# A change to a kernel

A Trainium2 kernel in raw Bass. Each change is traced through the code before it is run; then its result is given, and at the end why.

## The inputs

From the reference program:

~~~python
D_MODEL = 2048
BATCH = 1
SEQ = 512
DEPTH = 1
DEC_BATCH = 8
DEC_SEQ = 1
PAST_LEN = 256
PAGE_SIZE = 128
HEAD_DIM = 128
N_HEADS = D_MODEL // 256
N_KV = N_HEADS // 4
GQA_R = N_HEADS // N_KV
D_NSA = N_HEADS * HEAD_DIM
D_GM = D_MODEL // 2
SGU_GROUPS = D_GM // 128
SGU_GW = D_GM // SGU_GROUPS
CHUNK = 128
CMP_LEN = 32
CMP_STRIDE = 16
SEL_LEN = 64
N_SEL = 16
WINDOW = 512
N_BUCKETS = 32
MAX_DIST = 128
D_FF = 4 * D_MODEL
QBLOCK = 128
EPS = 1e-6
NEG = -1e30
FORCE = 1e6
N_IN = 2 * D_GM + D_NSA + 3 * 2 * N_KV * HEAD_DIM + 3 * N_HEADS + 2 * D_MODEL
kernel_name = 'hybrid_gmlp_nsa_decode_step'
_drawn_inputs = setup_inputs
def setup_inputs(seed: int = 0) -> dict:
    key = jax.random.key(seed)
    ks = jax.random.split(key, 32)
    n_pages = PAST_LEN // PAGE_SIZE
    n_pool = (5 * DEC_BATCH * n_pages) // 4
    win_buf = min(WINDOW, PAST_LEN)
    nrm = lambda k, shape, scale: jax.random.normal(k, shape, jnp.float32) * scale
    gain = lambda k, shape: 1.0 + 0.02 * jax.random.normal(k, shape, jnp.float32)
    page_table = jax.random.permutation(ks[0], n_pool)[:DEC_BATCH * n_pages]
    page_table = page_table.reshape(DEC_BATCH, n_pages).astype(jnp.int32)
    return {
        'x_prompt': nrm(ks[1], (BATCH, SEQ, D_MODEL), 1.0),
        'x_sample': nrm(ks[2], (DEC_BATCH, DEC_SEQ, D_MODEL), 1.0),
        'cache_cmp_kv': nrm(ks[3], (DEPTH, n_pool, PAGE_SIZE, 2, N_KV, HEAD_DIM), 1.0),
        'cache_sel_kv': nrm(ks[4], (DEPTH, n_pool, PAGE_SIZE, 2, N_KV, HEAD_DIM), 1.0),
        'state_win_kv': nrm(ks[5], (DEPTH, DEC_BATCH, win_buf, 2, N_KV, HEAD_DIM), 1.0),
        'page_table': page_table,
        'rel_bias': nrm(ks[6], (N_BUCKETS, N_HEADS), 0.5),
        'g_mix_norm': gain(ks[7], (DEPTH, D_MODEL)),
        'w_in': nrm(ks[8], (DEPTH, D_MODEL, N_IN), D_MODEL ** -0.5),
        'g_sgu': gain(ks[9], (DEPTH, D_GM)),
        'w_sgu': nrm(ks[10], (DEPTH, SGU_GROUPS, CHUNK, CHUNK), 0.5 * CHUNK ** -0.5),
        'b_sgu': 1.0 + nrm(ks[11], (DEPTH, SGU_GROUPS, CHUNK), 0.1),
        'g_q': gain(ks[12], (DEPTH, HEAD_DIM)),
        'g_k': gain(ks[13], (DEPTH, 3, HEAD_DIM)),
        'pos_cmp_k': nrm(ks[14], (DEPTH, CMP_LEN, HEAD_DIM), 0.1),
        'w_cmp_k': nrm(ks[15], (DEPTH, CMP_LEN, HEAD_DIM, HEAD_DIM), (CMP_LEN * HEAD_DIM) ** -0.5),
        'pos_cmp_v': nrm(ks[16], (DEPTH, CMP_LEN, HEAD_DIM), 0.1),
        'w_cmp_v': nrm(ks[17], (DEPTH, CMP_LEN, HEAD_DIM, HEAD_DIM), (CMP_LEN * HEAD_DIM) ** -0.5),
        'w_proj_gmlp': nrm(ks[18], (DEPTH, D_GM, D_MODEL), D_GM ** -0.5),
        'w_proj_nsa': nrm(ks[19], (DEPTH, D_NSA, D_MODEL), D_NSA ** -0.5),
        'w_out': nrm(ks[20], (DEPTH, D_MODEL, D_MODEL), D_MODEL ** -0.5),
        'g_mlp_norm': gain(ks[21], (DEPTH, D_MODEL)),
        'w_up': nrm(ks[22], (DEPTH, D_MODEL, D_FF), D_MODEL ** -0.5),
        'w_down': nrm(ks[23], (DEPTH, D_FF, D_MODEL), D_FF ** -0.5),
    }
def setup_inputs(seed=0):
    import zlib
    import numpy as np
    out = dict(_drawn_inputs(seed))
    spreads = {}
    factors = {'g_mix_norm': 2.73,
     'g_sgu': 2.832,
     'g_q': 8.0,
     'g_k': 8.0,
     'pos_cmp_k': 8.0,
     'g_mlp_norm': 3.158}
    for name, (base, spread) in spreads.items():
        noise = np.random.default_rng([zlib.crc32(name.encode()), seed]).standard_normal(out[name].shape)
        drawn = base * np.exp(spread * noise) if base else spread * noise
        out[name] = jnp.asarray(drawn.astype(out[name].dtype))
    for name, factor in factors.items():
        out[name] = (out[name] * factor).astype(out[name].dtype)
    return out
~~~

## The kernel

This version passes the check below. Parts that the changes do not touch are left out, as marked.

~~~python
from contextlib import ExitStack, contextmanager
import numpy as np
import concourse.bass as bass
from concourse import mybir
F32 = mybir.dt.float32
F32R = mybir.dt.float32r
I32 = mybir.dt.int32
ALU = mybir.AluOpType
ACT = mybir.ActivationFunctionType
P = 128
D_MODEL, SEQ, DEC, PAST, PAGE = 2048, 512, 8, 256, 128
HD, NH, NKV, REP = 128, 8, 2, 4
D_GM, GRP, D_FF = 1024, 8, 8192
CMP_LEN, STRIDE = 32, 16
# ... lines 15 to 18 left out
TOK = SEQ + DEC
HT = TOK // 2
KT = D_MODEL // P
CH = 4
CK = KT // CH
CW = CK * P
# ... lines 25 to 27 left out
U_CMP, U_KV, U_Q, U_VU, U_GATE = 0, 4, 12, 20, 36
# ... lines 29 to 72 left out
class Part:
# ... lines 74 to 98 left out
    def previous(self, steps=1):
# ... lines 100 to 107 left out
    def last_free(self, k):
# ... lines 109 to 111 left out
            return base_of(self.g, 1) + free_of(self.g)[same[-1]]
        if whole(self.g, 0):
            return None
        g = 0 if whole(self.g, 1) else self.g - 1
# ... lines 116 to 123 stand in the diff
W_PROMPT = (SEQ - CMP_LEN) // STRIDE + 1
W_SAMPLE = (PAST - CMP_LEN) // STRIDE + 1
W_USED = W_ALL
CJ = 8
# ... lines 128 to 131 left out
def seen(i):
    return (P * (i + 1) - CMP_LEN) // STRIDE + 1
class Steps:
    def __init__(self, eng, sem):
        self.eng, self.sem, self.n, self.local = eng, sem, 0, 0
    def did(self, ins):
        ins.then_inc(self.sem, 1)
        self.local += 1
        self.n = self.n + 1
        self.eng.wait_ge(self.sem, self.n)
# ... lines 142 to 150 left out
def build(nc, t):
    with ExitStack() as ctx:
        def sem(name):
            return ctx.enter_context(nc.semaphore(name))
        def dram(name, shape):
            return nc.dram_tensor(name, shape, F32).ap()
        base = nc.sbuf_base + (-nc.sbuf_base) % 64
        top = [base]
        def at(name, shape, offset, dt=F32):
            assert offset % 32 == 0, name
            size = 4 * int(np.prod(shape[1:]))
            assert offset + size <= nc.sbuf_usable_end, (name, offset + size - nc.sbuf_usable_end)
            return nc.alloc_sbuf_tensor_at(name, shape, dt, offset=offset)
# ... lines 164 to 168 left out
        w_raw = new("w_raw", [P, 4, 2 * CW])
        w_hi = new("w_hi", [P, CH, CW], F32R)
        w_lo = new("w_lo", [P, CH, CW], F32R)
        f0 = top[0]
        ones = new("ones", [P, P])
# ... lines 174 to 176 left out
        ident = new("ident", [P, P])
# ... lines 178 to 183 left out
        a_hi = new("a_hi", [P, KT, TOK], F32R)
        a_lo = new("a_lo", [P, KT, TOK], F32R)
# ... lines 186 to 213 left out
        gates = new("gates", [P, NCH + 1, N_GATE])
        r1 = top[0]
        kv_t = new("kv_t", [P, 4, STRIDE, W_ALL + 2])
# ... lines 217 to 223 stand in the diff
        ks_t = at("ks_t", [P, NKV, PAST + 4], r1b)
        kw_t = at("kw_t", [P, NKV, PAST + 4], r1b + 2080)
        sp = at("sp", [NH, 3, PAST + 4], r1b + 4160)
        p_s = at("p_s", [P, SEQ], r1b)
        p_w = at("p_w", [P, SEQ], r1b + 2048)
# ... lines 229 to 240 left out
        pt_sel = at("pt_sel", [P, NCH, P], r2 + 8192)
        pt_win = at("pt_win", [P, NCH, P], r2 + 10240)
        pt_cmp = at("pt_cmp", [P, P], r2 + 12288)
# ... lines 244 to 249 stand in the diff
        g_t = at("g_t", [2 * N_GATE, TOK], r2 + 8192 + 5120)
        v_g = at("v_g", [P, TOK], r3)
        vr_g = new("vr_g", [P, NCH, P])
        toep = new("toep", [P, SEQ])
        q_h = new("q_h", [P, SEQ])
# ... lines 255 to 264 left out
        b_hi = at("b_hi", [P, KT, TOK], o1, F32R)
        b_lo = at("b_lo", [P, KT, TOK], o1 + 4 * KT * TOK, F32R)
        o2 = o1 + 8 * KT * TOK
# ... lines 268 to 281 left out
        w_hi2 = at("w_hi2", [P, 2, CW], f0 + 4 * TOK, F32R)
        w_sum = at("w_sum", [P, BW], f0 + 4 * TOK + 4 * BW)
        w_lo2 = at("w_lo2", [P, 2, CW], f0 + 4 * TOK + 8 * BW, F32R)
        assert f0 + 4 * TOK + 8 * BW == f2 - 8 * TOK - 32
        w_lo_first = at("w_lo_first", [P, 2, CW], o3 + 4 * A_HALF + 16 + 16 * TOK, F32R)
# ... lines 287 to 292 left out
        mm = nc.alloc_psum_tensor("mm", [P, 4, 512], F32)
        aux = nc.alloc_psum_tensor("aux", [P, 4, 512], F32)
        rel_d = dram("rel_d", [NH, NREL])
        toep_d = dram("toep_d", [NH, P, SEQ])
        gate_d = dram("gate_d", [DEC, N_GATE])
        merge_d = dram("merge_d", [2 * MB, P, TOK])
        raw_loaded = [sem(f"raw_loaded{n}") for n in range(4)]
        hi_split = sem("hi_split")
        lo_split = sem("lo_split")
        chunk_done = sem("chunk_done")
        mm_read = sem("mm_read")
        a_ready = sem("a_ready")
        b_ready = sem("b_ready")
# ... lines 306 to 314 stand in the diff
        first_read = sem("first_read")
        squared = sem("squared")
        summed = sem("summed")
        norm_base = sem("norm_base")
        last_squared, x2_added = sem("last_squared"), sem("x2_added")
        norm_guess = sem("norm_guess")
        z_made = mm_read
        z_read = sem("z_read")
        z_stored = [sem(f"z_stored{n}") for n in range(2)]
        z_copied = sem("z_copied")
# ... lines 325 to 380 left out
        def carry(eng):
            if eng is nc.vector:
                eng.memset(small[:, 170:171], 0.0)
            else:
                eng.tensor_tensor(small[:, 171:172], ones[:, 0:1], ones[:, 0:1], ALU.mult)
# ... lines 386 to 389 left out
        def straight(n):
            return (n // 2, n % 2)
        def raw(u, c):
            return w_raw[:, 2 * u[1] + c // 2, (c % 2) * CW:(c % 2 + 1) * CW]
# ... lines 394 to 405 left out
        def source(p, k):
            if p.up:
                return fold(w_sum[:, :] if k in (2, 5) else w_raw[:, p.slots[(0, 1, None, 2, 0, None, 3)[k]], :])
            if k == 1:
                return w_sum[:, (p.q % 2) * CW:(p.q % 2 + 1) * CW]
            return fold(w_raw[:, p.slots[0 if k == 2 else 1], :])
# ... lines 412 to 436 left out
        N_NORM_K, N_NORM_C, N_NORM_V, N_NORM_X2 = 1, 9, 14, 15
        def n_norm_q(h):
            return 5 + h + (1 if h >= NH // 2 else 0)
# ... lines 440 to 452 stand in the diff
                              ).then_inc(raw_loaded[n], 16)
            with sp_.Fori(2, UNITS // 2) as i:
                for n in range(4):
                    sp_.wait_ge(lo_split, 8 * i - 8 + 2 * n + 2)
                    sp_.dma_start(w_raw[:, n, :], t["w"][2 * i + n // 2, :, (n % 2) * 2 * CW:(n % 2 + 1) * 2 * CW]
                                  ).then_inc(raw_loaded[n], 16)
            def load(src, n):
                sp_.dma_start(w_raw[:, n, :], src).then_inc(ff_loaded[n], 16)
            p = Part(0, U0)
            for n in range(4):
                sp_.wait_ge(lo_split, 4 * (UNITS - 2) + 2 * n + 2)
# ... lines 464 to 468 left out
            def freed_by_up(p, k):
                if k == 1:
                    sp_.wait_ge(ff_sum, p.sums + 4)
                else:
                    sp_.wait_ge(ff_lo, p.e + (4, None, 5, 7)[k])
                return p.slots[(2, 1, 0, 3)[k]]
            def freed_by_down(p, k):
                sp_.wait_ge(ff_lo, p.e + 3 + k)
# ... lines 477 to 497 left out
            with sp_.Fori(2, NG - 1) as g:
# ... lines 499 to 504 left out
            for n in (2, 3):
                sp_.wait_ge(y_added[n], 32 * (NG - 1))
            sp_.dma_start(y_old[:, :, :, :, :].rearrange("p m t h c -> p (m t) (h c)"),
# ... lines 508 to 510 left out
            sp_.wait_ge(ff_read, Part(NG, D3).read + 2)
            sp_.dma_start(out[1][:, :, HT:TOK], y[:, :, 1, 1, :]).then_inc(last_stored, 16)
            sp_.wait_ge(ff_read, Part(NG, D3).read + 3)
            sp_.dma_start(out[0], y[:, :, 0, :, :].rearrange("p m h c -> p m (h c)")).then_inc(last_stored, 16)
            sp_.wait_ge(y_last, 2)
            sp_.dma_start(out[1][:, 1, 0:HT], y[:, 1, 1, 0, :]).then_inc(last_stored, 16)
            sp_.wait_ge(last_stored, 64)
        @block.tensor
        def _(pe):
            def unit(u, ah, al, ready, need, hooks=(), before=None, projections=False,
# ... lines 521 to 524 left out
                for c in range(CH):
# ... lines 526 to 538 left out
                    final = c % 2 == 1 if projections else c == CH - 1
                    for k in range(CK):
                        kt = CK * c + k
                        wh, wl = w_hi[:, c, k * P:(k + 1) * P], w_lo[:, c, k * P:(k + 1) * P]
                        for w, a, part in ((wh, ah, 0), (wh, al, 1), (wl, ah, 2)):
                            for h in range(2):
                                last = pe.matmul(mm[:, 2 * v + h, 0:HT], w, a[:, kt, h * HT:(h + 1) * HT],
                                                 start=first and k == 0 and part == 0,
                                                 stop=final and k == CK - 1 and part == 2)
                        if k == CK - 1:
# ... lines 549 to 553 left out
            def norm_sum(n, src=None, made=None, banks=0):
                src = sq if src is None else src
                pe.wait_ge(*(made or (squared, n)))
                pe.wait_ge(norm_base, n)
                for h in range(2):
                    last = pe.matmul(aux[:, banks + h, 0:HT], ones[:, :], src[:, h * HT:(h + 1) * HT],
                                     start=True, stop=True)
                last.then_inc(summed, 1)
            def turn_v(j):
                def go():
                    pe.wait_ge(z_made, U_KV + 2 * j + 2)
                    pe.wait_ge(v_row_made, j)
                    pe.wait_ge(page_read, 4 * j + 4)
                    for k in range(NCH):
                        last = pe.transpose(aux[:, 2, k * P:(k + 1) * P], z[:, 1, k * P:(k + 1) * P], ident[:, :])
                    last.then_inc(v_turned, 1)
                return go
            def turn_pages(b):
                def go():
# ... lines 573 to 576 left out
                    for g in range(NPG):
                        for q in range(4):
                            last = pe.transpose(aux[:, 2 + g, q * P:(q + 1) * P],
                                                pages[:, p, g, q * P:(q + 1) * P], ident[:, :])
                        last.then_inc(page_turned, 1)
                return go
            x_need = lambda c: CK * (c + 1)
# ... lines 584 to 588 left out
            def x_sum():
                pe.wait_ge(x_added, 1)
                for h in range(2):
                    last = pe.matmul(aux[:, h, 0:HT], ones[:, :], x_two[:, 0, h * HT:(h + 1) * HT],
# ... lines 593 to 601 stand in the diff
                    for k in range(CK):
                        kt = CK * c + k
                        if u == 0:
                            pe.wait_ge(a_ready, kt + 1)
                        wh, wl = w_hi[:, n % CH, k * P:(k + 1) * P], w_lo[:, n % CH, k * P:(k + 1) * P]
                        for w, a, part in ((wh, a_hi, 0), (wh, a_lo, 1), (wl, a_hi, 2)):
                            for h in range(2):
                                last = pe.matmul(mm[:, 2 * u + h, 0:HT], w, a[:, kt, h * HT:(h + 1) * HT],
                                                 start=kt == 0 and part == 0, stop=kt == KT - 1 and part == 2)
                    last.then_inc(chunk_done, 1)
            first_units()
            unit(straight(2), a_hi, a_lo, a_ready, x_need, [None, None, None, x_sum])
            unit(straight(3), a_hi, a_lo, a_ready, x_need, [None, rel_row_sums])
            pe.wait_ge(rel_done, 1)
            for j in range(4):
                unit(straight(U_KV + 2 * j), a_hi, a_lo, a_ready, x_need,
                     [None, turn_v(j - 1) if j else None, turn_pages(2 * j)])
                unit(straight(U_KV + 2 * j + 1), a_hi, a_lo, a_ready, x_need,
                     [None, lambda: norm_sum(N_NORM_K + j), turn_pages(2 * j + 1)])
            def compress(n):
                def go():
                    kv, part = divmod(n, CMP_LEN // CJ)
                    if n == 0:
                        pe.wait_ge(page_read, NPG * DEC)
                        pe.wait_ge(z_copied, U_KV)
# ... lines 627 to 631 left out
                    for jj in range(CJ):
                        j = part * CJ + jj
                        last = pe.matmul(aux[:, 2 + kv, 0:NKV * (W_ALL + 1)], w_cmp[:, n % 2, jj, :],
                                         kv_t[:, NKV * kv:NKV * (kv + 1), j % STRIDE, j // STRIDE:j // STRIDE + W_ALL + 1],
# ... lines 636 to 638 left out
            def gate_sums():
# ... lines 640 to 642 left out
                for kt in range(KT):
                    for part, a in enumerate((a_hi, a_lo)):
                        for h in range(2):
                            last = pe.matmul(aux[0:2 * N_GATE, 2 + h, 0:HT], wg_parts[:, kt, :],
                                             a[:, kt, h * HT:(h + 1) * HT],
                                             start=kt == 0 and part == 0, stop=kt == KT - 1 and part == 1)
                last.then_inc(gates_summed, 1)
            def turn_gates():
                pe.wait_ge(g_t_made, 1)
                for tb in range(NCH + 1):
                    o = min(P * tb, TOK - P)
                    last = pe.transpose(aux[:, 3, 2 * N_GATE * tb:2 * N_GATE * (tb + 1)], g_t[:, o:o + P],
                                        ident[0:2 * N_GATE, 0:2 * N_GATE])
                last.then_inc(gates_turned, 1)
            def key_windows_sum():
                pe.wait_ge(squared, N_NORM_C)
                pe.wait_ge(norm_base, N_NORM_C)
                pe.matmul(aux[:, 0, 0:NKV * W_USED], ones[:, :], sq[:, 0:NKV * W_USED], start=True, stop=True
# ... lines 661 to 710 left out
            def smp_turn_probs(b):
                def go():
                    pe.wait_ge(smp_probs, b + 1)
                    i8 = ident[0:NH, 0:NH]
                    for br in range(2):
                        for k in range(NPG):
                            dst, src = aux[:, 0, (2 * br + k) * NH:(2 * br + k + 1) * NH], sp[:, br, k * P:(k + 1) * P]
# ... lines 718 to 769 left out
            def turn_probs(g, h, i):
                def go():
# ... lines 772 to 775 left out
                    pe.transpose(aux[0:32, 2, 0:P], p_c[:, 0:32], ident[:, :]).then_inc(p_turned, 1)
# ... lines 777 to 942 left out
        def _(act):
            steps = Steps(act, act_step)
            run = act.activation
            def hi(u, c):
                n = num(u)
                if c % 2 == 0:
                    act.wait_ge(raw_loaded[2 * u[1] + c // 2], 16 * (u[0] + 1))
                if not (type(n) is int and n == 0):
                    act.wait_ge(chunk_done, 4 * n - 3 + c)
                run(w_hi[:, c, :], raw(u, c), ACT.Copy).then_inc(hi_split, 1)
            def beside(u, jobs=(), first=None):
                if first:
                    first()
                for c in range(CH):
                    hi(after(u), c)
                    if c < len(jobs) and jobs[c]:
                        jobs[c]()
            def guess(n, w=TOK):
                act.wait_ge(norm_base, n + 1)
                steps.did(run(nr[:, 0:w], na[:, 0:w], ACT.Ln))
                steps.did(run(nr[:, 0:w], nr[:, 0:w], ACT.Exp, scale=-0.5))
                run(nq[:, 0:w], nr[:, 0:w], ACT.Square).then_inc(norm_guess, 1)
            act.dma_start(gains[:, 0:44], t["gains"]).then_inc(gains_loaded, 16)
            act.wait_ge(cell_set, 1)
            run(small[:, 172:173], small[:, 173:174], ACT.Copy)
# ... lines 968 to 974 stand in the diff
                run(w_hi[:, n % CH, :], raw((0, u), c), ACT.Copy).then_inc(hi_split, 1)
            def x_hi(kt):
                for n, (k0, k1) in enumerate(X_PIECES):
                    if kt == k0:
                        act.wait_ge(x_loaded[n], 16)
                run(a_hi[:, kt, :], x_raw[:, kt, :], ACT.Copy, scale=g_mix[:, kt:kt + 1]).then_inc(act_hi, 1)
            def x_chunk(c):
                x_hi(CK * c)
                first_hi(2 * c)
                for kt in range(CK * c + 1, CK * (c + 1)):
                    x_hi(kt)
                first_hi(2 * c + 1)
            def x_square(kt):
                run(x_two[:, kt, :], x_raw[:, kt, :], ACT.Square).then_inc(x_squared, 1)
# ... lines 989 to 992 left out
            def store(n):
                act.wait_ge(z_made, n + 1)
                act.dma_start(t["kv_t"][n], z_first[:, n, :] if n < 2 else z[:, n % 2, :]).then_inc(z_stored[n % 2], 16)
            def square(n, u, src):
                act.wait_ge(z_made, num(u) + 1)
                act.wait_ge(summed, n)
                run(sq[:, :], src, ACT.Square).then_inc(squared, 1)
            def v_rows(j):
                act.wait_ge(v_turned, j + 1)
                run(v_row[:, j, :, :], aux[:, 2, :].rearrange("p (k d) -> p k d", k=NCH), ACT.Copy
                    ).then_inc(v_row_made, 1)
            def x_squares(k0):
                for kt in range(k0, k0 + 4):
                    x_square(kt)
            beside(straight(1), [lambda: x_squares(8), lambda: x_squares(12)])
# ... lines 1008 to 1015 stand in the diff
                square(N_NORM_K + j, straight(U_KV + 2 * j), z[:, 0, :])
                beside(straight(U_KV + 2 * j + 1), [None, lambda: guess(N_NORM_K + j)])
                store(U_KV + 2 * j + 1)
            def wg_hi():
                act.wait_ge(wg_loaded, 16)
                run(wg_parts[:, :, 0:N_GATE], wg_raw[:, :, :], ACT.Copy).then_inc(wg_hi_made, 1)
            def gates_tanh():
                act.wait_ge(gz_made, 1)
                run(gz[:, :, :], gz[:, :, :], ACT.Tanh, scale=0.5).then_inc(gz_tanh, 1)
            def square_windows():
                act.wait_ge(kc_made, 1)
                act.wait_ge(summed, N_NORM_C)
                run(sq[:, 0:NKV * W_USED], kc_t[:, :, :].rearrange("p g w -> p (g w)"), ACT.Square
                    ).then_inc(squared, 1)
            for h in range(NH):
                n = U_Q + h
# ... lines 1032 to 1036 left out
                beside(straight(n), jobs)
                square(n_norm_q(h), straight(n), z[:, n % 2, :])
            def smp_exps(b):
                act.wait_ge(smp_max, b + 1)
                for n, w in enumerate((PAST + 1, PAST + 1, W_SAMPLE)):
                    last = run(sp[:, n, 0:w], sp[:, n, 0:w], ACT.Exp, bias=mn[0:NH, n:n + 1],
                               accum_out=ls[0:NH, GATE_OF[n]:GATE_OF[n] + 1])
                last.then_inc(smp_exp, 1)
            def smp_ks_in(b):
                act.wait_ge(smp_kturned, 2 * b + 1)
                run(ks_t[:, :, 0:PAST], aux[:, 0, :].rearrange("p (g k) -> p g k", g=NKV), ACT.Copy,
                    scale=g_k[:, 1:2]).then_inc(smp_ks, 1)
            def gelu(b, p, dst):
                act.wait_ge(z_made, U_VU + 2 * b + p + 1)
                run(dst[:, b, :], z[:, p, :], ACT.Gelu_apprx_tanh).then_inc(z_read, 1)
# ... lines 1052 to 1054 left out
            def copy_queries(h):
                act.wait_ge(scored, NCH * h)
                run(q_h[:, :], q_t[:, h, 0:SEQ], ACT.Copy).then_inc(q_copied, 1)
            def smp_pair(b):
                gelu(b, 0, v_t)
                beside((U_VU // 2 + b, 1), [lambda: smp_exps(b)])
                gelu(b, 1, u_t)
            beside((U_VU // 2, 0), [lambda: guess(n_norm_q(NH - 1)), None, None, lambda: smp_ks_in(0)])
            smp_pair(0)
            with act.Fori(1, DEC - 1) as b:
                beside((U_VU // 2 + b, 0), [None, None, lambda: smp_ks_in(b)])
# ... lines 1066 to 1068 left out
            beside((U_VU // 2 + DEC - 1, 0), [None, lambda: copy_queries(0), lambda: smp_ks_in(DEC - 1)])
            smp_pair(DEC - 1)
            def exps(a, i):
                act.wait_ge(s_max, a + 1)
                for n, (x, w) in enumerate(((p_s, P * (i + 1)), (p_w, P * (i + 1)), (p_c, seen(i)))):
                    last = run(x[:, 0:w], x[:, 0:w], ACT.Exp, bias=mn[:, n:n + 1],
                               accum_out=ls[:, GATE_OF[n]:GATE_OF[n] + 1])
                last.then_inc(s_exp, 1)
            def probs_out(a, i):
                act.wait_ge(p_turned, a + 1)
                run(pt_sel[:, 0:i + 1, :], aux[:, 0, 0:P * (i + 1)].rearrange("p (k q) -> p k q", k=i + 1),
                    ACT.Copy).then_inc(pt_sel_made, 1)
            def copy_values(h):
                act.wait_ge(v_normed, 1)
                act.wait_ge(aux3_read, 6 * h)
                run(v_g[:, :], v_t[:, h, :], ACT.Copy).then_inc(v_copied, 1)
            def mixed(kt):
                act.wait_ge(chunk_done, CH * (U_PROJ - 1) + kt // CK + 1)
                src = u_t[:, kt, :] if kt < GRP else q_t[:, kt - GRP, :]
                run(a_hi[:, kt, :], src, ACT.Copy).then_inc(act_hi, 1)
# ... lines 1089 to 1091 left out
            def head(h, ahead, extra=None):
                for i in range(NCH):
# ... lines 1094 to 1100 left out
                    if i == NCH - 1 and not ahead:
                        jobs = [lambda: mixed_tiles(0, CK), None, jobs[2], lambda: (act.wait_ge(u_mixed, NH), mixed_tiles(CK, GRP))]
                    beside(u, jobs, first=lambda: exps(a, i))
                    act.wait_ge(z_made, num(u) + 1)
                    run(z[:, i % 2, :], z[:, i % 2, :], ACT.Tanh, scale=0.5).then_inc(g_tanh, 1)
# ... lines 1106 to 1113 left out
            def split_hi(count, dst, src, func=ACT.Copy):
                act.wait_ge(act_src, count)
                run(dst, src, func).then_inc(act_hi, 1)
# ... lines 1117 to 1120 left out
            def operands_hi(j):
# ... lines 1122 to 1125 left out
                run(at_t[:, j, 0:A_HALF], ops[:, :, :].rearrange("p a b -> p (a b)"), ACT.Copy).then_inc(at_hi, 1)
            def ff_hi_in(p, k, free=None):
# ... lines 1128 to 1132 left out
                run(hi_of(p, k), source(p, k), ACT.Copy).then_inc(ff_hi, 1)
# ... lines 1134 to 1143 left out
            act.wait_ge(chunk_done, CH * UNITS)
# ... lines 1145 to 1151 left out
            run(nx[:, 1, :], x2_15[:, :], ACT.Square).then_inc(last_squared, 1)
            act.wait_ge(at_src, 5 * KP - 1)
            run(at_t[:, KP - 1, T2 * HT:A_HALF], ops_15[:, T2, :], ACT.Copy).then_inc(at_hi, 1)
# ... lines 1155 to 1158 left out
            def copy(p, n):
# ... lines 1160 to 1162 left out
                run(hid[p.pair][:, (0, 1, 3, 2)[n], :], bank(5 if n == 2 else p.x), ACT.Copy).then_inc(ff_copied, 1)
# ... lines 1164 to 1171 left out
            def copy_c21(p, m=0):
# ... lines 1173 to 1175 left out
                run(dst, bank(p.x + m), ACT.Copy).then_inc(ff_c21, 1)
            def square_hidden(g, r):
                for n in range(2):
                    act.wait_ge(ff_h, 4 * g + 2 * r + n + 1)
                    c = hid[r][:, 2 * n:2 * n + 2, :].rearrange("p a b -> p (a b)")
                    run(c, c, ACT.Square).then_inc(ff_sq, 1)
            def hidden_hi(g, r, n):
# ... lines 1183 to 1188 left out
                src = hid[r][:, :, :] if n == 0 else t_of(g, r)[:, :, :]
                cols = slice(0, 4 * HT) if n == 0 else slice(4 * HT, A_HALF)
                run(fb_of(g)[:, r, cols], src.rearrange("p a b -> p (a b)"), ACT.Copy).then_inc(ff_bhi, 1)
            def x2_guess(n):
                base, r, q = (nx[:, k, :] for k in range(3))
# ... lines 1194 to 1196 left out
                else:
                    steps.did(run(r, r, ACT.Exp, scale=-0.5))
                    run(q, r, ACT.Square).then_inc(norm_guess, 1)
# ... lines 1200 to 1279 left out
            for p in range(2):
                act.wait_ge(z_stored[p], 16 * (U_Q // 2))
        @block.vector
        def _(dve):
# ... lines 1284 to 1289 left out
            def beside(u, jobs=(), first=None):
                if first:
                    first()
                for c in range(CH):
                    lo(after(u), c)
                    if c < len(jobs) and jobs[c]:
                        jobs[c]()
            def mean(n, count, w=None, banks=0):
                dve.wait_ge(summed, n + 1)
                dst, src = ((halves(na[:, :]), aux[:, banks:banks + 2, 0:HT]) if w is None else
                            (na[:, 0:w], aux[:, 0, 0:w]))
                dve.tensor_scalar(dst, src, 1.0 / count, EPS, ALU.mult, ALU.add).then_inc(norm_base, 1)
# ... lines 1302 to 1305 left out
            def scale_out(u, dst):
                dve.wait_ge(chunk_done, CH * num(u) + CH)
                dve.tensor_tensor(halves(dst), pair(u[1]), halves(rstd[:, :]), ALU.mult).then_inc(mm_read, 1)
            def rel_rows():
# ... lines 1310 to 1312 left out
                o = SEQ - 1 - PAST
# ... lines 1314 to 1316 left out
            def first_lo(n):
                dve.wait_ge(hi_split, n + 1)
                dve.tensor_tensor(w_lo[:, n % CH, :], raw((0, n % 2), n // 2), w_hi[:, n % CH, :].bitcast(F32),
# ... lines 1320 to 1324 left out
            for c in range(CH):
                x_lo(CK * c)
                first_lo(2 * c)
                for kt in range(CK * c + 1, CK * (c + 1)):
                    x_lo(kt)
                first_lo(2 * c + 1)
            def x_sum(k, d, far):
                dve.wait_ge(x_squared, min(k + far + d, KT))
                return dve.tensor_tensor(x_two[:, k:k + d, :], x_two[:, k:k + d, :],
                                         x_two[:, k + far:k + far + d, :], ALU.add)
            def first_copy(u):
                dve.wait_ge(chunk_done, 2 * CH - 1 + u)
                dve.tensor_copy(halves(z_first[:, u, :]), pair(u)).then_inc(first_read, 1)
            def first_scale(u):
                dve.wait_ge(first_read, u + 1)
                dve.tensor_tensor(z_first[:, u, :], z_first[:, u, :], rstd[:, :], ALU.mult).then_inc(mm_read, 1)
            def z_free(n):
                if 4 <= n < U_Q + 2:
                    dve.wait_ge(z_stored[n % 2], 16 * min(n // 2, U_Q // 2))
                if 4 <= n < U_KV + 2:
# ... lines 1345 to 1351 stand in the diff
            beside(straight(2), [None, None, None, lambda: mean(0, D_MODEL)])
            newton(0, rstd[:, :])
            for u in range(2):
                first_scale(u)
            z_free(2)
            scale_out(straight(2), z[:, 0, :])
            beside(straight(3), [None, rel_rows])
            z_free(3)
            scale_out(straight(3), z[:, 1, :])
# ... lines 1361 to 1367 left out
            def pages_in(h):
                for k in range(NPG):
                    dve.wait_ge(page_turned, 2 * h + k + 1)
                    o = (SEQ + PAST * h + PAGE * k) // STRIDE
                    dve.tensor_copy(kv_t[:, :, :, o:o + PAGE // STRIDE],
                                    aux[:, 2 + k, :].rearrange("p (q w j) -> p q j w", q=4, j=STRIDE)
                                    ).then_inc(page_read, 1)
            for j in range(4):
                n = U_KV + 2 * j
                beside(straight(n), [None, None, lambda: pages_in(2 * j)])
                z_free(n)
                scale_out(straight(n), z[:, 0, :])
                beside(straight(n + 1), [None, lambda: mean(N_NORM_K + j, HD),
                                         lambda: (key_norm(j), pages_in(2 * j + 1))])
                z_free(n + 1)
                scale_out(straight(n + 1), z[:, 1, :])
                dve.wait_ge(mm_read, n + 2)
                dve.tensor_copy(v_new[:, j, :], z[:, 1, SEQ:TOK])
# ... lines 1386 to 1389 left out
            def compressed(kv, dst, made):
                dve.wait_ge(cmp_used, (kv + 1) * CMP_LEN // CJ)
                src = aux[:, 2 + kv, 0:NKV * (W_ALL + 1)].rearrange("p (g w) -> p g w", g=NKV)
                steps.did(dve.tensor_copy(vs_tmp[:, kv:kv + 1], src[:, 0, W_ALL:W_ALL + 1]))
                dve.tensor_scalar(dst[:, :, :], src[:, :, 0:W_USED], vs_tmp[:, kv:kv + 1], None, ALU.add
# ... lines 1395 to 1510 left out
            dve.wait_ge(consts_set, 2)
# ... lines 1512 to 1575 left out
            def group(h, i):
# ... lines 1577 to 1580 left out
                if i == 3:
# ... lines 1582 to 1587 left out
                    dve.tensor_tensor(u_t[:, h, 0:SEQ], u_t[:, h, 0:SEQ], na[:, 0:SEQ], ALU.mult).then_inc(u_mixed, 1)
# ... lines 1589 to 1592 left out
            def mixed(first, end):
                for kt in range(first, end):
                    src = u_t[:, kt, :] if kt < GRP else q_t[:, kt - GRP, :]
                    dve.wait_ge(act_hi, KT + kt + 1)
# ... lines 1597 to 1623 left out
            head(NH - 1, [[None] * CH] * 3 + [[lambda: mixed(0, CK), None, None, lambda: (dve.wait_ge(u_mixed, NH), mixed(CK, GRP))]])
            dve.wait_ge(aux3_read, 6 * NH)
            mixed(GRP, KT)
            with dve.Fori(0, MB // 2) as i:
                for p in range(2):
# ... lines 1629 to 1636 left out
                    dve.wait_ge(chunk_done, CH * n + CH)
# ... lines 1638 to 1641 left out
                    dve.wait_ge(act_hi, 2 * KT + m + 1)
# ... lines 1643 to 1666 left out
            def x2_sum(i, p):
                u = (U_OUT // 2 + i, p)
                dve.wait_ge(x_in_loaded[p], 16 * i + 16)
                dve.wait_ge(chunk_done, CH * num(u) + CH)
# ... lines 1671 to 1700 left out
            def down_sum(p, n):
# ... lines 1702 to 1707 left out
                if n == 1:
# ... lines 1709 to 1711 left out
                    dve.tensor_tensor(w, a21, w_raw[:, above, 0:CW], ALU.subtract).then_inc(ff_sum, 1)
# ... lines 1713 to 1731 left out
            def c_in(p, n):
# ... lines 1733 to 1736 left out
                dst, src = ((c11, bank(p.x + 1)), (c22, c21), (c12, bank(5)))[n]
                dve.tensor_tensor(dst, dst, src, ALU.add).then_inc(ff_read, 1)
            def cs_in(p, n):
# ... lines 1740 to 1743 left out
                dst, src = ((y[:, :, 0, 0, :], mm[:, 2:4, 0:HT]), (y[:, :, 1, 1, :], y[:, :, 1, 0, :]),
                            (y[:, :, 0, 1, :], aux[:, 0:2, 0:HT]))[n]
                dve.tensor_tensor(dst, dst, src, ALU.add).then_inc(ff_read, 1)
# ... lines 1747 to 1767 left out
            def hidden_lo(g, r, n):
                dve.wait_ge(ff_bhi, 4 * g + 2 * r + n + 1)
                src = hid[r][:, :, :] if n == 0 else t_of(g, r)[:, :, :]
# ... lines 1771 to 1778 left out
            def x2_scale(n):
                base, r, q = (nx[:, k, :] for k in range(3))
# ... lines 1781 to 1915 left out
            with dve.Fori(2, NG - 1) as g:
                body(g)
            body(NG - 1)
            body(NG)
# ... lines 1920 to 1925 stand in the diff
            pool.dma_start(rb[0:NB, :], t["rel_bias"]).then_inc(consts_loaded, 16)
            pool.dma_start(w00, t["w_00"].to_broadcast([P, GRP])).then_inc(consts_loaded, 16)
# ... lines 1928 to 1936 stand in the diff
            steps.did(pool.memset(vc_p[:, :, :], 0.0))
            pool.memset(qm[:, :, :], 0.0).then_inc(consts_set, 1)
            def load_w_cmp(n):
                pool.dma_start(w_cmp[:, n % 2, :, :], t["w_cmp"][n]).then_inc(cmp_loaded[n % 2], 16)
# ... lines 1941 to 1944 left out
            pool.wait_ge(table_loaded, 16)
            pool.wait_ge(a_ready, KT)
            load_pages(0, 0)
            load_pages(1, 1)
# ... lines 1949 to 1961 stand in the diff
            pool.dma_start(toep_d, bass.AP(tensor=rel_d.tensor, offset=P - 1,
                                           ap=[[NREL, NH], [-1, P], [1, SEQ]])).then_inc(toep_stored, 16)
            load_w_cmp(0)
            load_w_cmp(1)
# ... lines 1966 to 1975 left out
            def load_stage(b, kv, loaded):
                cut = slice(kv * NKV * HD, (kv + 1) * NKV * HD)
                for k in range(NPG):
                    page = pool.value_load(table[0:1, bass.ds(NPG * b + k, 1)], min_val=0, max_val=N_POOL - 1)
                    pool.dma_start(stage[:, k, cut], t["cache_sel"][page][:, cut]).then_inc(loaded, 16)
                pool.dma_start(stage[:, 2:4, cut], t["state"][b].rearrange("(c p) n -> p c n", c=2)[:, :, cut]
                               ).then_inc(loaded, 16)
# ... lines 1983 to 1991 left out
            def smp_pair(b, ahead):
# ... lines 1993 to 1997 left out
                    pool.wait_ge(smp_kturned, 2 * b + 2)
                    load_keys(b + 1)
                pool.wait_ge(z_read, 2 * b + 1)
# ... lines 2001 to 2006 stand in the diff
            pool.wait_ge(smp_read, DEC)
            pool.memset(pt_cmp[:, :], 0.0).then_inc(pads_set, 1)
            pool.dma_start(wm[:, :, :], t["w_mix"]).then_inc(gm_loaded, 16)
# ... lines 2010 to 2012 left out
            pool.affine_select(out=wm[:, :, :], in_=wm[:, :, :], compare_op=ALU.is_ge, fill=0.0, base=0,
                               pattern=[[0, GRP], [1, P]], channel_multiplier=-1).then_inc(w_masked, 1)
            pool.wait_ge(v_normed, 1)
            pool.dma_start(t["v_t"], v_t[:, :, SEQ - P:TOK]).then_inc(v_stored, 16)
# ... lines 2017 to 2171 left out
~~~

## The check

Each version is built for the chip and then run in the instruction-level simulator with its race detector on. The run must end, and the outputs must be finite and agree with the reference within bounds. A version can fail by a data race, a semaphore race, a deadlock, NaN or inf, wrong values, a read of memory that it has not written, or a refusal by the build. The simulator fills memory that was never written with NaN and refuses most reads of bytes that still belong to an earlier tile.

## Change 1, to the kernel above

~~~diff
--- before.py
+++ after.py
@@ -116,8 +116,8 @@
         old = 0 if whole(self.g, 1) else 1
         same = [e for e in range(len(ring_of(old))) if ring_of(old)[e] == ring[i]]
         return base_of(g, 1) + free_of(old)[same[-1]]
-X_PIECES = ((0, 1), (1, CK), (CK, 6), (6, 2 * CK), (2 * CK, 3 * CK), (3 * CK, KT))
-FIRST_W = {0: 0, 1: 2, 3: 1, 4: 3}
+X_PIECES = ((0, 1), (1, 2), (2, CK), (CK, 6), (6, 2 * CK), (2 * CK, 3 * CK), (3 * CK, KT))
+FIRST_W = {0: (0, 0, 1), 2: (2, 0, 1), 3: (0, 1, 2), 4: (2, 1, 2), 5: (1, 0, 2), 6: (3, 0, 2)}
 L_ALL = SEQ + DEC * PAST
 W_ALL = L_ALL // STRIDE
 KVT_W = L_ALL + CMP_LEN
@@ -217,7 +217,6 @@
         r1_end = top[0]
         x_raw = at("x_raw", [P, KT, TOK], r1)
         x_two = at("x_two", [P, KT, TOK], zone)
-        z_first = x_two[:, 2 * CH:2 * CH + 2, :]
         u_t = at("u_t", [P, GRP, TOK], r1)
         v_t = at("v_t", [P, GRP, TOK], r1 + 4 * GRP * TOK)
         r1b = r1 + 8 * GRP * TOK
@@ -244,6 +243,7 @@
         r3 = top[0]
         sq = new("sq", [P, TOK])
         acc_v = new("acc_v", [P, TOK])
+        z_first = at("z_first", [P, 2, TOK], r3 + 4 * TOK)
         wg_parts = at("wg_parts", [P, KT, 2 * N_GATE], r2 + 8192, F32R)
         wg_raw = at("wg_raw", [P, KT, N_GATE], r2 + 8192 + 3072)
         gz = at("gz", [P, NCH + 1, N_GATE], r2 + 8192 + 4608)
@@ -306,9 +306,10 @@
         act_hi = sem("act_hi")
         act_src = sem("act_src")
         x_loaded = [sem(f"x_loaded{n}") for n in range(len(X_PIECES))]
+        first_loaded = [sem(f"first_loaded{u}") for u in range(2)]
         gains_loaded = sem("gains_loaded")
         consts_loaded = sem("consts_loaded")
-        consts_set = sem("consts_set")
+        consts_set, ones_set = sem("consts_set"), sem("ones_set")
         cell_set = sem("cell_set")
         x_squared = sem("x_squared")
         x_added = sem("x_added")
@@ -440,13 +441,16 @@
         block = ctx.enter_context(nc.Block())
         @block.sync
         def _(sp_):
+            def load_first(v, c0, c1, loaded):
+                o = (v % 2) * 2 * CW
+                sp_.dma_start(w_raw[:, v, c0 * CW:c1 * CW], t["w"][v // 2, :, o + c0 * CW:o + c1 * CW]
+                              ).then_inc(loaded, 16)
             for n, (k0, k1) in enumerate(X_PIECES):
                 sp_.dma_start(x_raw[:, k0:k1, :], t["x_t"][k0:k1].rearrange("k p n -> p k n")
                               ).then_inc(x_loaded[n], 16)
                 if n in FIRST_W:
-                    v = FIRST_W[n]
-                    sp_.dma_start(w_raw[:, v, :], t["w"][v // 2, :, (v % 2) * 2 * CW:(v % 2 + 1) * 2 * CW]
-                                  ).then_inc(raw_loaded[v], 16)
+                    v, c0, c1 = FIRST_W[n]
+                    load_first(v, c0, c1, first_loaded[v // 2] if (c0, c1) == (0, 1) else raw_loaded[v])
             for n, made in enumerate((3, 7, 4, 8)):
                 sp_.wait_ge(lo_split, made)
                 sp_.dma_start(w_raw[:, n, :], t["w"][2 + n // 2, :, (n % 2) * 2 * CW:(n % 2 + 1) * 2 * CW]
@@ -593,9 +597,10 @@
                                      start=True, stop=True)
                 last.then_inc(summed, 1)
             def first_units():
+                pe.wait_ge(ones_set, 1)
+                for n in range(17):
+                    pe.matmul(aux[:, 3, 0:P], ones[:, :], ones[:, :], start=True, stop=True)
                 pe.wait_ge(consts_set, 1)
-                for n in range(5):
-                    pe.matmul(aux[:, 3, 0:P], ones[:, :], ones[:, :], start=True, stop=True)
                 for n in range(2 * CH):
                     c, u = n // 2, n % 2
                     pe.wait_ge(lo_split, n + 1)
@@ -968,7 +973,9 @@
             act.wait_ge(gains_loaded, 16)
             def first_hi(n):
                 c, u = n // 2, n % 2
-                if c % 2 == 0:
+                if c == 0:
+                    act.wait_ge(first_loaded[u], 16)
+                else:
                     act.wait_ge(raw_loaded[2 * u + c // 2], 16)
                 if n >= CH:
                     act.wait_ge(chunk_done, n - CH + 1)
@@ -1008,8 +1015,14 @@
             beside(straight(2), [None, None, None, lambda: guess(0)])
             store(0)
             store(1)
-            beside(straight(3), [None, lambda: store(2)])
+            def rows_out(n):
+                act.wait_ge(z_made, n + 1)
+                src = z_first[:, n, 0:SEQ] if n < 2 else z[:, n % 2, 0:SEQ]
+                run(kv_t[:, n, :, 0:SEQ // STRIDE], src.rearrange("p (w j) -> p j w", j=STRIDE), ACT.Copy
+                    ).then_inc(z_copied, 1)
+            beside(straight(3), [lambda: rows_out(0), lambda: (store(2), rows_out(1)), lambda: rows_out(2)])
             store(3)
+            rows_out(3)
             for j in range(4):
                 beside(straight(U_KV + 2 * j), [None, (lambda: v_rows(j - 1)) if j else None])
                 store(U_KV + 2 * j)
@@ -1345,7 +1358,7 @@
                     dve.wait_ge(z_copied, n - 1)
                 if n > U_KV + 1 and n % 2 == 1:
                     dve.wait_ge(v_row_made, min((n - U_KV) // 2, 4))
-            beside(straight(1), [lambda: (steps.did(x_sum(0, 4, 8)), first_copy(0)),
+            beside(straight(1), [lambda: (first_copy(0), steps.did(x_sum(0, 4, 8))),
                                  lambda: (first_copy(1), steps.did(x_sum(4, 4, 8))),
                                  lambda: steps.did(x_sum(0, 4, 4)),
                                  lambda: (steps.did(x_sum(0, 2, 2)), x_sum(0, 1, 1).then_inc(x_added, 1))])
@@ -1920,6 +1933,7 @@
         @block.gpsimd
         def _(pool):
             steps = Steps(pool, pool_step)
+            pool.memset(ones[:, :], 1.0).then_inc(ones_set, 1)
             pool.memset(small[:, 173:174], 0.0).then_inc(cell_set, 1)
             pool.wait_ge(cell_set, 1)
             pool.dma_start(oh[:, :], t["one_hot"]).then_inc(consts_loaded, 16)
@@ -1928,9 +1942,8 @@
             pool.dma_start(table[:, :], t["table"]).then_inc(table_loaded, 16)
             steps.did(pool.memset(rb[NB:NB + 1, :], NEG))
             steps.did(pool.memset(ident[:, :], 0.0))
-            steps.did(pool.affine_select(out=ident[:, :], in_=ident[:, :], compare_op=ALU.not_equal, fill=1.0,
-                                         base=0, pattern=[[-1, P]], channel_multiplier=1))
-            pool.memset(ones[:, :], 1.0).then_inc(consts_set, 1)
+            pool.affine_select(out=ident[:, :], in_=ident[:, :], compare_op=ALU.not_equal, fill=1.0, base=0,
+                               pattern=[[-1, P]], channel_multiplier=1).then_inc(consts_set, 1)
             pool.wait_ge(consts_set, 1)
             steps.did(pool.memset(minus_half, -0.5))
             steps.did(pool.memset(vx_t[:, :, :], 0.0))
@@ -1949,13 +1962,6 @@
             pool.wait_ge(summed, 1)
             for s in range(4):
                 pool.dma_start(kv_t[:, s, :, W_ALL:W_ALL + 2], t["pos"][s // NKV]).then_inc(pos_loaded, 16)
-            for n in range(U_KV):
-                pool.wait_ge(z_made, n + 1)
-                src = z_first[:, n, 0:SEQ] if n < 2 else z[:, n % 2, 0:SEQ]
-                pool.tensor_copy(kv_t[:, n, :, 0:SEQ // STRIDE],
-                                 src.rearrange("p (w j) -> p j w", j=STRIDE)).then_inc(z_copied, 1)
-            pool.wait_ge(z_copied, 1)
-            steps.did(pool.memset(acc_v[:, :], 0.0))
             pool.wait_ge(rel_done, 1)
             pool.dma_start(rel_d, rel_row[:, :]).then_inc(rel_stored, 16)
             pool.wait_ge(rel_stored, 16)
@@ -2001,6 +2007,10 @@
                 pool.wait_ge(v_acc, b)
                 steps.did(pool.tensor_tensor(sq[:, :], v_t[:, b, :], v_t[:, b, :], ALU.mult))
                 pool.tensor_tensor(acc_v[:, :], acc_v[:, :], sq[:, :], ALU.add).then_inc(v_acc, 1)
+            pool.wait_ge(z_copied, U_KV)
+            for n in range(2):
+                pool.wait_ge(z_stored[n], 16 * (U_Q // 2))
+            steps.did(pool.memset(acc_v[:, :], 0.0))
             with steps.loop(0, DEC - 1, 1) as b:
                 smp_pair(b, True)
             smp_pair(DEC - 1, False)
~~~

### Trace

1. Hunks in order.
- `X_PIECES` grows to seven pieces, and `FIRST_W` gives (slot, first chunk, end chunk).
- `z_first` leaves `x_two[:, 8:10]` for r3 + 4*TOK.
- New semaphores are `first_loaded[0..1]` and `ones_set`, plus one more `x_loaded`.
- `load_first` loads parts of `w_raw` slots.
- PE warm-up is 17 matmuls into aux bank 3, before the `consts_set` wait.
- `first_hi` waits `first_loaded[u]` for c == 0.
- `rows_out` on ACT replaces the Pool copies of z into `kv_t`, and increments `z_copied`.
- DVE swaps `first_copy(0)` and the first `x_sum`.
- Pool moves the `ones` memset to the front and puts the `consts_set` increment on the affine_select. It drops the z copies and moves the `acc_v` memset in front of the `smp_pair` loop, behind waits on `z_copied` and `z_stored`.

2. Weight loads. n=0 loads slot 0 chunk 0 to `first_loaded[0]`; n=2 loads slot 2 chunk 0 to `first_loaded[1]`. n=3 and n=4 load the second halves to `raw_loaded[0]` and `[2]`; n=5 and n=6 load whole slots 1 and 3. Each `raw_loaded` gets 16 once, as before. `first_hi(0)` and `(1)` are c=0 with u=0 and 1. `first_hi(2)` and `(3)` wait `raw_loaded[0]` and `[2]`. c=2 and c=3 read slots 1 and 3: c=2 waits `raw_loaded[2*u + 1]`, and c=3 computes `2 * u + 3 // 2`, the same index. All bytes read are covered. Source offset: v=1 gives o = 2*CW in `t["w"][0]`, v=2 gives row 1 with o=0, which matches the old slices.

3. Can the next DMA into slot 0 confuse a waiter at 16? It waits `lo_split` 3, that is, lo 0, 1 and 2. Lo 2 needs hi 2, which already waited `raw_loaded[0]` at 16. Lo 0 needs hi 0, which waited `first_loaded[0]`. Slots 1, 2 and 3 use 7, 4 and 8: the last of n=4,6, then n=1,3, then n=5,7. The later target 32 for unit 2 still holds.

4. x pieces start at 0, 1, 2, 4, 6, 8 and 12. `x_hi` waits when kt == k0, so each piece is awaited at its first tile. `x_lo`'s wait is left out, but it follows ACT work on the same tile in the printed chunk order.

5. `ones`. The memset raises `ones_set`, which PE awaits before warm-up. Does any other reader lose its wait? DVE waits `consts_set` 2. Pool's `carry` reads `ones` after `pool.wait_ge(consts_set, 1)`, now raised by the affine_select. The Trainium skill's GPSIMD page says that each core serves its own partitions and moves on only after its share, and that completion needs all eight cores. So completion of the affine_select covers the earlier memset. The affine_select reads `ident` behind `steps.did` of its memset, and `Steps.n` counts what is issued, so one fewer step is consistent. `cell_set` is untouched.

6. Warm-up output lands in aux[:, 3, 0:128] with start and stop. Nobody reads it. The next users of bank 3 on PE are `turn_pages` and others; the skill's TensorE page states that matmuls complete in program order. Both operands are fp32 in SBUF and 128 columns fit a bank.

7. `first_copy(0)` now precedes `x_sum(0, 4, 8)`. Formerly `z_first` was x_two tiles 8 and 9, so the sum had to read them first. The new address removes that overlap. `first_copy(0)` waits `chunk_done` 7, `first_copy(1)` waits 8; PE reaches both without the sums. The sum waits `x_squared` 12, which ACT raises from `x_squares(8)` without waiting on DVE's job. No cycle.

8. New bytes of `z_first`: 2*520*4 = 4160, from r3+2080 to r3+6240. With 32-byte packing, `acc_v` is r3+2080..4160, `vr_g` ..6208 and `toep` starts at 6208, so 32 bytes of `toep` are shared. `sq` (r3..2080) is not. Could g_t or wg buffers reach here? They end at r2+15392; the old code kept `acc_v` zero from early on through that time, so they cannot cover `acc_v`, and they cannot reach beyond it without doing so.

9. Who overwrites `z_first`? The `acc_v` memset now waits `z_copied` 4 and each `z_stored` at 16*6 = 96. Units 0 to 11 store six times per parity, so 96 means every store has landed, `store(0)` and `store(1)` included. `vr_g` and `toep` writers are in left-out lines. The `vr_g` writer belongs to the prompt phase; Pool passes the same waits before it, and DVE passes `z_stored` 96 in `z_free(12)` and `(13)`. Whether a `toep` load stands in lines 1966 to 1975 cannot be read; this stays a residual doubt.

10. `rows_out` against `kv_t`, which shares r1 with `x_raw` (33280 bytes). `rows_out(0)` waits `z_made` 1. That comes from `first_scale(0)`, behind `rstd`, behind `summed`, behind all 16 `x_squared`; and `first_copy` waited `chunk_done`, which needed every `a_ready`, hence `x_lo`. So all readers of `x_raw` are finished. `pages_in` writes columns from 32 upward and `pos` writes 160 and 161, both apart from 0:32.

11. `rows_out` shapes: src `p (w j) -> p j w` is 16 by 32, dst is 16 by 32 with unit step. An ACT fp32 Copy is legal SBUF to SBUF and keeps the values.

12. Deadlock walk. ACT in `beside(straight(3))`: hi of unit 4 chunk 0 waits `chunk_done` 13; `rows_out(0)` needs `z_made` 1; `store(2)` needs 3. DVE raises 1 and 2 from `first_scale`, and 3 from `scale_out(straight(2))` at `chunk_done` 12, all before its own `beside(straight(3))`. `rows_out(3)` needs 4, at `chunk_done` 16; unit 3's weights were split in the preceding `beside`. DVE's `z_free(4)` needs `z_copied` 3, from `rows_out(2)`; `z_free(5)` needs 4. Both arise without later DVE work. `z[:, 0]` is thus not overwritten before row 2 is copied, nor `z[:, 1]` before row 3.

13. Removed Pool waits: `z_made` 1 to 4 and `z_copied` 1. After them came `rel_done`, the `rel_d` store and `load_w_cmp`. `rel_done` waits on its own producer. `w_cmp`'s address is not printed; if it lay over `x_two`, `summed` 1 already covers the squares, and `z_first` is no longer there. PE still waits `z_copied` U_KV before compressing.

14. Pool blocking later: `z_stored` 96 needs units up to 11, whose pages Pool has loaded before that point in the visible order. `acc_v` is first read in `smp_pair(0)`, after `steps.did` of the memset. `v_acc` counts are unchanged.

15. Weighing: no fault follows from printed lines. The riskiest access is `z_first` over `acc_v`, `vr_g` and the head of `toep`. It is closed for `acc_v` by `pool.wait_ge(z_stored[n], 16 * (U_Q // 2))` with `pool.wait_ge(z_copied, U_KV)`. An unseen early user of the bytes above `acc_v` that no wait orders could show as a data race. The forecast is a pass.

Verdict before the run: it passes the check (chance of passing: 77 in 100).

### Result

The version passed the check. It also gave the right result on a Trainium2 chip.

## Why change 1 passed

A near version failed with a data race:

~~~text
RaceCondition: Single-core race (core 0)
WRITE(x_two_72) without proper synchronization with prior op WRITE(x_two_72) which is Activation instruction #36, but this WRITE is only synchronized with Activation instructions through #35.
Prior Instruction I-8824 : ACT Activation out=[dt.float32@x_two_72_set+4160:[[8320, 128], [1, 520]]] in=[dt.float32@x_raw_71_set+4160:[[8320, 128], [1, 520]], 0, 1, 0] func=ActivationFunctionType.Square  update:S[x_squared]++1
Current Instruction I-11297 : DVE TensorCopy wait:S[chunk_done]>=7 out=[dt.float32@x_two_72_set+4160:[[8320, 128], [1, 520]]] in=[dt.float32@mm_set:[[2048, 128], [512, 2], [1, 260]]]  update:S[first_read]++1
~~~

From that version to this one:

~~~diff
--- before.py
+++ after.py
@@ -218,5 +218,4 @@
         x_raw = at("x_raw", [P, KT, TOK], r1)
         x_two = at("x_two", [P, KT, TOK], zone)
-        z_first = x_two[:, 2 * CH:2 * CH + 2, :]
         u_t = at("u_t", [P, GRP, TOK], r1)
         v_t = at("v_t", [P, GRP, TOK], r1 + 4 * GRP * TOK)
@@ -245,4 +244,5 @@
         sq = new("sq", [P, TOK])
         acc_v = new("acc_v", [P, TOK])
+        z_first = at("z_first", [P, 2, TOK], r3 + 4 * TOK)
         wg_parts = at("wg_parts", [P, KT, 2 * N_GATE], r2 + 8192, F32R)
         wg_raw = at("wg_raw", [P, KT, N_GATE], r2 + 8192 + 3072)
@@ -1963,6 +1963,4 @@
             for s in range(4):
                 pool.dma_start(kv_t[:, s, :, W_ALL:W_ALL + 2], t["pos"][s // NKV]).then_inc(pos_loaded, 16)
-            pool.wait_ge(z_copied, 1)
-            steps.did(pool.memset(acc_v[:, :], 0.0))
             pool.wait_ge(rel_done, 1)
             pool.dma_start(rel_d, rel_row[:, :]).then_inc(rel_stored, 16)
@@ -2010,4 +2008,8 @@
                 steps.did(pool.tensor_tensor(sq[:, :], v_t[:, b, :], v_t[:, b, :], ALU.mult))
                 pool.tensor_tensor(acc_v[:, :], acc_v[:, :], sq[:, :], ALU.add).then_inc(v_acc, 1)
+            pool.wait_ge(z_copied, U_KV)
+            for n in range(2):
+                pool.wait_ge(z_stored[n], 16 * (U_Q // 2))
+            steps.did(pool.memset(acc_v[:, :], 0.0))
             with steps.loop(0, DEC - 1, 1) as b:
                 smp_pair(b, True)
~~~

The easiest place to break is the swapped pair `(first_copy(0), steps.did(x_sum(0, 4, 8)))`. `first_copy(0)` waits only for `chunk_done` 7. That orders it after PE's seventh chunk and says nothing about ACT's `x_squares(8)`.

In the near version `z_first` was still `x_two[:, 2 * CH:2 * CH + 2, :]`, tiles 8 and 9. The message names exactly that pair: I-8824, the ACT Square into `x_two` at element 4160 (8 * 520, tile 8), and I-11297, the DVE TensorCopy with `chunk_done` >= 7. In the kernel before the change, the sum came first; its `x_squared` 12 wait ordered the square, and it had already read tiles 8 to 11. By the code, the near version's sum would also have read copied products in tile 8 (not run).

Here `z_first = at("z_first", [P, 2, TOK], r3 + 4 * TOK)` takes the copy out of `x_two`. The new bytes cover `acc_v`, so Pool's early memset had to leave. It now waits for `z_copied` 4 and for 96 on each `z_stored`, so both ACT's row copies and its stores have finished reading. The rule, that a semaphore wait orders only what its increments follow, comes from the code and the message.

The trace in hindsight. Step 7 decided it, with steps 8 and 9 for the new address. Step 7 gives the sum's read as what the old order protected; the near version's message shows the Square's write into tile 8, which the old `x_squared` 12 wait also ordered. The new address closes both. The recounts hold: 4160 bytes up to r3+6240, 32 bytes shared with `toep`, 96 per parity, `chunk_done` 13 and `z_copied` 3 and 4. Step 8 inferred the upper limit of the gate buffers from the old zeroing of `acc_v`. Steps 9 and 14 rested on left-out lines for the writers of `vr_g` and `toep` and for the page loads. The pass settles these doubts for the simulator, and the chip run gave the right result.

To carry over. When a copy is moved ahead of an operation on the same engine, list the semaphore waits that operation supplied, and check every access to the copy's destination bytes against the waits that remain. If the destination is moved instead, check the initialisation and readers of its new bytes.
